# A change to a kernel

A Trainium2 kernel in raw Bass. Each change is traced through the code before it is run; then its result is given, and at the end why.

## The inputs

From the reference program:

~~~python
D_MODEL = 2048
BATCH = 1
SEQ = 512
DEPTH = 1
DEC_BATCH = 8
DEC_SEQ = 8
PAST_LEN = 4096
PAGE_SIZE = 128
H_RET = 4
DK_RET = 128
DV_RET = 256
H_GLA = 4
DK_GLA = 128
DV_GLA = 256
GLA_RANK = 16
GLA_TEMP = 16.0
D_MIX = H_RET * DV_RET + H_GLA * DV_GLA
CHUNK = 64
ROPE_BASE = 10000.0
PEER_HEADS = 8
PEER_NKEYS = 128
PEER_DQ = 256
PEER_TOPK = 16
PEER_BLOCK = 128
N_EXPERTS = PEER_NKEYS * PEER_NKEYS
EPS = 1e-6
IN_SPLITS = (H_RET * DK_RET, H_RET * DK_RET, H_RET * DV_RET, H_RET * DV_RET,
             H_GLA * DK_GLA, H_GLA * DK_GLA, H_GLA * DV_GLA, H_GLA * DV_GLA, GLA_RANK)
D_IN = sum(IN_SPLITS)
IN_CUTS = tuple(int(c) for c in np.cumsum(IN_SPLITS)[:-1])
kernel_name = "hymba_retnet_gla_peer_step"
_drawn_inputs = setup_inputs
def setup_inputs(seed: int = 0) -> dict:
    key = jax.random.key(seed)
    ks = jax.random.split(key, 20)
    n = jax.random.normal
    f32 = jnp.float32
    return {
        "x_prompt": n(ks[0], (BATCH, SEQ, D_MODEL), f32),
        "x_sample": n(ks[1], (DEC_BATCH, DEC_SEQ, D_MODEL), f32),
        "state_ret": 0.5 * n(ks[2], (DEPTH, DEC_BATCH, H_RET, DK_RET, DV_RET), f32),
        "state_gla": 0.5 * n(ks[3], (DEPTH, DEC_BATCH, H_GLA, DK_GLA, DV_GLA), f32),
        "w_norm_mix": 1.0 + 0.01 * n(ks[4], (DEPTH, D_MODEL), f32),
        "w_in": n(ks[5], (DEPTH, D_MODEL, D_IN), f32) * D_MODEL ** -0.5,
        "w_gla_a2": n(ks[6], (DEPTH, GLA_RANK, H_GLA * DK_GLA), f32) * GLA_RANK ** -0.5,
        "b_gla_a": 0.1 * n(ks[7], (DEPTH, H_GLA * DK_GLA), f32),
        "gn_ret_w": 1.0 + 0.01 * n(ks[8], (DEPTH, H_RET, DV_RET), f32),
        "gn_ret_b": 0.01 * n(ks[9], (DEPTH, H_RET, DV_RET), f32),
        "gn_gla_w": 1.0 + 0.01 * n(ks[10], (DEPTH, H_GLA, DV_GLA), f32),
        "w_out": n(ks[11], (DEPTH, D_MIX, D_MODEL), f32) * D_MIX ** -0.5,
        "w_norm_ffn": 1.0 + 0.01 * n(ks[12], (DEPTH, D_MODEL), f32),
        "w_pq": n(ks[13], (DEPTH, D_MODEL, PEER_HEADS * PEER_DQ), f32) * D_MODEL ** -0.5,
        "sub_keys1": n(ks[14], (DEPTH, PEER_HEADS, PEER_NKEYS, PEER_DQ // 2), f32) * (PEER_DQ // 2) ** -0.5,
        "sub_keys2": n(ks[15], (DEPTH, PEER_HEADS, PEER_NKEYS, PEER_DQ // 2), f32) * (PEER_DQ // 2) ** -0.5,
        "u_tab": n(ks[16], (DEPTH, N_EXPERTS, D_MODEL), f32) * D_MODEL ** -0.5,
        "v_tab": 0.5 * n(ks[17], (DEPTH, N_EXPERTS, D_MODEL), f32),
        "w_norm_final": 1.0 + 0.01 * n(ks[18], (D_MODEL,), f32),
    }
def setup_inputs(seed=0):
    import zlib
    import numpy as np
    out = dict(_drawn_inputs(seed))
    spreads = {}
    factors = {'gn_ret_w': 131.441,
     'gn_ret_b': 123.162,
     'gn_gla_w': 130.406,
     'w_norm_final': 182.834,
     'w_norm_ffn': 34.981}
    for name, (base, spread) in spreads.items():
        noise = np.random.default_rng([zlib.crc32(name.encode()), seed]).standard_normal(out[name].shape)
        drawn = base * np.exp(spread * noise) if base else spread * noise
        out[name] = __import__('jax').numpy.asarray(drawn.astype(out[name].dtype))
    for name, factor in factors.items():
        out[name] = (out[name] * factor).astype(out[name].dtype)
    return out
~~~

## The kernel

This version passes the check below. Parts that the changes do not touch are left out, as marked.

~~~python
# ... lines 1 to 3 stand in the diff
from concourse import mybir
F32 = mybir.dt.float32
F32R = mybir.dt.float32r
U32 = mybir.dt.uint32
ALU = mybir.AluOpType
ACT = mybir.ActivationFunctionType
AX = mybir.AxisListType
P = 128
D = 2048
KT = D // P
SEQ, NSEQ, LSEQ = 512, 8, 8
NSMP = NSEQ * LSEQ
TILES = SEQ // P + 1
PTILES = TILES - 1
TP = TILES * P
PAST = 4096
EPS = 1e-6
H, DK, DV = 4, 128, 256
RANK, TEMP = 16, 16.0
PROJ = 2 * (2 * H * DK + 2 * H * DV)
NB = 512
KQ = 4
QR, KR, VR, GR, QG, KG, VG, GG = 0, 512, 1024, 2048, 3072, 3584, 4096, 5120
SUB, BLK = 8, 32
LOG_A_MIN = -20.0
EXP_MAX = 80.0
HEADS, NKEYS, TOPK, DQ = 8, 128, 16, 128
HK = HEADS * TOPK
# ... lines 32 to 39 left out
NGATHER = HK + HK // 2
# ... lines 41 to 50 left out
class Steps:
    def __init__(self, eng, sem):
        self.eng, self.sem, self.base, self.n, self.offset = eng, sem, 0, 0, 0
# ... lines 54 to 59 left out
        self.base, self.n = base + self.offset, 0
def tile_rows(t):
    return P if t < PTILES else NSMP
def bcast(ap, axis, count):
    shape = list(ap.shape)
    shape.insert(axis, count)
    return ap.unsqueeze(axis).broadcast_to(shape)
class Alloc:
    def __init__(self, nc, ctx, name):
        self.nc, self.ctx, self.name, self.sems = nc, ctx, name, []
        ctx.callback(self.clear)
    def clear(self):
        for sem in self.sems:
            self.nc.gpsimd.sem_clear(sem)
        self.nc.all_engine_barrier()
    def sb(self, name, shape, dt=F32):
        return self.ctx.enter_context(self.nc.sbuf_tensor(f"{self.name}_{name}", shape, dt))
    def ps(self, name, shape):
        return self.ctx.enter_context(self.nc.psum_tensor(f"{self.name}_{name}", shape, F32))
    def sem(self, name):
        self.sems.append(self.ctx.enter_context(self.nc.semaphore(f"{self.name}_{name}")))
        return self.sems[-1]
    def gpsimd_dma_sem(self, name):
        return self.nc.alloc_semaphore(f"{self.name}_{name}")
def newton_rsqrt(nc, dve, out, mean, root, tmp):
# ... lines 85 to 89 left out
    dve.wait()
    dve(nc.vector.tensor_scalar(tmp, tmp, -0.5, 1.5, ALU.mult, ALU.add))
    dve.wait()
# ... lines 93 to 99 stand in the diff
        a = Alloc(nc, ctx, name)
        if dense is None:
# ... lines 102 to 118 stand in the diff
        if w_col_dram is not None:
            w_col = a.sb("w_col", [P, KT])
            ss, mean, root, rstd, tmp = (a.sb(s, [P, TILES]) for s in ("ss", "mean", "root", "rstd", "tmp"))
            w_col_in, squared, meaned, rooted, normed, dstep = (
                a.sem(s) for s in ("w_col_in", "squared", "meaned", "rooted", "normed", "dstep"))
        if late:
            junk, halved = a.sb("junk", [P, D]), a.sem("halved")
        if row is not None:
            row_stored = a.gpsimd_dma_sem("row_stored")
        if small is not None:
            sraw = X[1][:]
            shi, slo = (w[0][:].rearrange("p k n -> p (k n)") for w in (whi, wlo))
            half = [turn[0][:].rearrange("p a b -> p (a b)"), turn[1][:, 0, :]]
            spread = [turn[2][0:RANK, t, :] for t in range(PTILES)] + [turn[1][0:RANK, 1, 0:NSMP]]
            sstage, slow = junk[0:RANK, 0:SEQ + NSMP], junk[0:RANK, D // 2:D // 2 + NSMP]
# ... lines 134 to 137 left out
        if residual is not None:
            rstep, squared = a.sem("rstep"), a.sem("squared")
# ... lines 140 to 162 left out
        def _(sp):
            def load_x(t):
                wait(sp, turned, 4 * (t - 1))
                if late:
                    wait(sp, squared, t - 1)
                if row is not None and t > 1 and t % 2 == 0:
                    sp.wait_ge(row_stored, 16)
                R = tile_rows(t)
                sp.dma_start(X[t % 2][0:R, :], src[t * P:t * P + R, :]).then_inc(x_in[t % 2], 16)
# ... lines 172 to 179 stand in the diff
            load(0, 3)
            for t in range(2, TILES):
                load_x(t)
            if small is not None:
                sp.wait_ge(turned, 4 * PTILES)
                sp.wait_ge(squared, PTILES)
                sp.dma_start(sraw, small[0].rearrange("p k n -> p (k n)")).then_inc(small_in, 16)
# ... lines 187 to 192 stand in the diff
                pool.wait_ge(normed, 1)
                pool.dma_start(row[0], X[0][:]).then_inc(row_stored, 16)
                pool.wait_ge(normed, TILES)
                for x in range(2):
                    pool.dma_start(row[1, x * NSMP:(x + 1) * NSMP, :], X[PTILES % 2][0:NSMP, :]).then_inc(row_stored, 16)
                pool.wait_ge(row_stored, 48)
        @block.scalar
        def _(act):
            def root_of_mean(t):
                R, at = tile_rows(t), slice(t, t + 1)
                nc.scalar.activation(junk[0:R, :], X[t % 2][0:R, :], ACT.Square, accum_out=ss[0:R, at]).then_inc(squared, 1)
                act.wait_ge(meaned, t + 1)
                nc.scalar.activation(root[0:R, at], mean[0:R, at], ACT.Sqrt).then_inc(rooted, 1)
            def split_rows_hi(t, b):
                g, R = 4 * t + b, tile_rows(t)
                act.wait_ge(turned, g + 1)
# ... lines 209 to 218 left out
            def split_hi(blk, q):
                act.wait_ge(raw_in[q], 16 * (blk + 1))
                if q < KQ - 1:
                    wait(act, unit_done, (KQ - 1) * (blk - 1) + q + 1)
                else:
                    wait(act, bank_done, TILES * blk)
                nc.scalar.copy(whi[q][:], raw[q][:]).then_inc(hi_done, 1)
            def load_residual(blk, t):
                R = tile_rows(t)
                act.dma_start(resid[t][0:R, :], residual[t * P:t * P + R, bass.ds(blk * NB, NB)]).then_inc(resid_in[t], 16)
            def evacuate(blk, t):
# ... lines 230 to 243 left out
                act.dma_start(dst[t * P:(t + 1) * P, bass.ds(blk * NB, NB)], stage[t][:]).then_inc(stored[t], 16)
                if residual is not None:
                    nc.scalar.activation(resid[t][:], stage[t][:], ACT.Square,
                                         accum_out=squares[:, blk, t:t + 1]).then_inc(squared, 1)
                    act.wait_ge(squared, TILES * blk + t + 1)
                    if blk < blocks - 1:
                        load_residual(blk + 1, t)
            if ident_dram is not None:
                act.dma_start(ident[:], ident_dram).then_inc(ident_in, 16)
            if w_col_dram is not None:
                act.dma_start(w_col[:], w_col_dram).then_inc(w_col_in, 16)
# ... lines 255 to 267 stand in the diff
                root_of_mean(0)
            for t in range(1, TILES):
                for b in range(4):
                    split_rows_hi(t, b)
                if late:
                    act.wait_ge(x_in[t % 2], 16 * (t // 2 + 1))
# ... lines 274 to 276 left out
            evacuate(0, PTILES)
            def block(blk):
                for q in range(1, KQ):
# ... lines 280 to 285 left out
            if small is not None:
                act.wait_ge(small_in, 16)
                act.wait_ge(unit_done, (KQ - 1) * (blocks - 1) + 1)
                nc.scalar.copy(shi, sraw).then_inc(small_hi, 1)
                act.wait_ge(small_done, 1)
                nc.scalar.copy(sstage[:, 0:SEQ], half[0][0:RANK, :]).then_inc(small_copied, 1)
                nc.scalar.copy(slow, half[1][0:RANK, NSMP:P]).then_inc(small_copied, 1)
                act.wait_ge(small_copied, 2)
                act.wait_ge(small_scaled, 2)
                act.dma_start(small[1], sstage).then_inc(small_stored, 16)
# ... lines 296 to 301 left out
        def _(vec):
            dve = Steps(vec, dstep) if w_col_dram is not None else None
            def norm_late(t):
                R, at = tile_rows(t), slice(t, t + 1)
                vec.wait_ge(squared, t + 1)
                nc.vector.tensor_scalar(mean[0:R, at], ss[0:R, at], 1.0 / D, EPS, ALU.mult, ALU.add).then_inc(meaned, 1)
# ... lines 308 to 311 left out
            def norm_all():
                dve(nc.vector.tensor_reduce(ss[:], squares[:].rearrange("p b t -> p t b"), AX.X, ALU.add))
                dve.wait()
                nc.vector.tensor_scalar(mean[:], ss[:], 1.0 / D, EPS, ALU.mult, ALU.add).then_inc(meaned, 1)
# ... lines 316 to 318 left out
            def scale(t):
                R, at = tile_rows(t), slice(t, t + 1)
                vec.wait_ge(x_in[t % 2], 16 * (t // 2 + 1))
                nc.vector.tensor_scalar(X[t % 2][0:R, :], X[t % 2][0:R, :], rstd[0:R, at], None, ALU.mult).then_inc(normed, 1)
# ... lines 323 to 335 left out
            def split_lo(blk, q):
                vec.wait_ge(hi_done, KQ * blk + q + 1)
                nc.vector.tensor_tensor(wlo[q][:], raw[q][:], whi[q][:].bitcast(F32), ALU.subtract).then_inc(lo_done, 1)
# ... lines 339 to 397 left out
            if small is not None:
# ... lines 399 to 406 left out
                nc.vector.tensor_tensor(sstage[:, SEQ:SEQ + NSMP], half[1][0:RANK, 0:NSMP], slow, ALU.add).then_inc(small_summed, 1)
# ... lines 408 to 414 left out
        def _(pe):
            def turn_rows(t, b):
                g, R = 4 * t + b, tile_rows(t)
                if b == 0:
                    if scaled:
                        pe.wait_ge(normed, t + 1)
                    else:
                        pe.wait_ge(x_in[t % 2], 16 * (t // 2 + 1))
# ... lines 423 to 426 left out
                ins.then_inc(turned, 1)
            def products(blk, q, t):
                if q == 0:
                    wait(pe, staged, TILES * (blk - 1) + t + 1)
                for k in range(ks):
                    kk = q * ks + k
                    first, end = kk == 0, kk == KT - 1
# ... lines 434 to 443 left out
            def steady(blk):
                for q in range(KQ):
                    if small is not None and isinstance(blk, int) and q == KQ - 1:
                        small_products()
                    pe.wait_ge(lo_done, KQ * blk + q + 1)
# ... lines 449 to 464 left out
            if ident_dram is not None:
# ... lines 466 to 468 left out
            for t in range(TILES):
                for q in range(KQ):
# ... lines 471 to 475 left out
            middle(pe, steady)
            steady(blocks - 1)
# ... lines 478 to 484 stand in the diff
        a = Alloc(nc, ctx, name)
        qk_r = a.sb("qk_r", [P, 8, DK])
        v_r = a.sb("v_r", [P, H, DV])
        g_r = a.sb("g_r", [P, H * DV])
        qk_g = a.sb("qk_g", [P, 8, DK])
        v_g = a.sb("v_g", [P, H, DV])
# ... lines 491 to 513 stand in the diff
        rb = a.sb("rb", [P, 8, DK // 2])
        kd, kd_s = a.sb("kd", [P, H, DK]), a.sb("kd_s", [NSMP, H, DK])
        qT = a.sb("qT", [P, H, P])
# ... lines 517 to 537 left out
        klr, klr_s = a.sb("klr", [P, H, DK]), a.sb("klr_s", [NSMP, H, DK])
        qc_s = a.sb("qc_s", [P, H, NSMP])
        sdec, sdec_s = a.sb("sdec", [P, H]), a.sb("sdec_s", [P, H, NSEQ])
        S8 = [a.sb(f"S8_{s}", [P, NSEQ, DV]) for s in range(2)]
        qm = a.sb("qm", [P, NSEQ * (NSMP + LSEQ)])
        km = a.sb("km", [NSMP, NSEQ, DK])
        tr = [a.ps(f"tr{b}", [P, 4, P]) for b in range(2)]
        sc = a.ps("sc", [P, 4 * P])
        op = [a.ps(f"o{b}", [P, 2, DV]) for b in range(2)]
        st = [a.ps(f"st{b}", [P, 2, DV]) for b in range(2)]
# ... lines 548 to 555 stand in the diff
        (z_made, z_log, la_made, args_made, decays_made, g_turned, g_weighted, g_scored, g_masked, g_out, g_read, kl_turned,
         kl_copied, g_squared, g_silu, g_mixed) = (a.sem(s) for s in (
             "z_made", "z_log", "la_made", "args_made", "decays_made", "g_turned", "g_weighted", "g_scored", "g_masked",
             "g_out", "g_read", "kl_turned", "kl_copied", "g_squared", "g_silu", "g_mixed"))
# ... lines 560 to 567 stand in the diff
        block = ctx.enter_context(nc.Block())
        def rows(t):
            return NSMP if t == SMP else P
        def front(t):
            return 0 if t == SMP else t + 1
        def heads_at(t):
            return (None, None) if t == PTILES - 1 else (2 * front(t), 2 * front(t) + 1)
        st_order, sums_order = [], []
        for t in [SMP] + list(range(PTILES)):
# ... lines 577 to 589 left out
        def seg(t, kind):
            R = rows(t)
            G = R // BLK
            size = {"D": H * G * 4 * BLK, "O1": H * BLK, "O2": 2 * H * BLK, "O3": 3 * H * BLK,
                    "Q8": H * R, "QO": 3 * H * BLK, "QC": H * R, "KL": H * R}
            at = 0
            for k, n in size.items():
                if R == NSMP and k in ("O1", "O2", "O3", "QO"):
                    continue
                if k == kind:
# ... lines 600 to 606 stand in the diff
                flat = buf[:].rearrange("p a b -> p (a b)") if len(buf.shape) == 3 else buf[:]
                R = rows(t)
                sp.dma_start(flat[0:R, :], proj[t * P:t * P + R, col:col + 1024]).then_inc(sem, 16)
# ... lines 610 to 625 left out
                wait(sp, g_mixed, t)
                part(g_g, g_g_in, t, GG)
# ... lines 628 to 635 stand in the diff
            load_qk_r(0)
            for g in range(2):
# ... lines 638 to 641 left out
            for n in range(3):
                sp.dma_start(gnb[:, n, :], gn[n].partition_broadcast(P)).then_inc(norm_in, 16)
            load_qk_r(1)
            load_vg_g(0)
            for t in range(1, PTILES):
                load_vg_r(t)
                load_qk_g(t)
# ... lines 649 to 654 stand in the diff
            sp.dma_start(new_states[0][1].rearrange("h d v -> d h v"), S_g[:]).then_inc(final_out, 16)
            sp.wait_ge(final_out, 32)
        @block.gpsimd
        def _(pool):
            def move_in(n):
                s, group, h = n % 2, n // H, n % H
                wait(pool, s8_out[s], 16 * (n // 2))
                pool.dma_start(S8[s][:], states[group][:, h].rearrange("b d v -> d b v")).then_inc(s8_in[s], 16)
            def move_out(n):
                s, group, h = n % 2, n // H, n % H
                pool.wait_ge(st_used, st_at["head", n, 1] + 1)
                pool.dma_start(new_states[1][group][:, h].rearrange("b d v -> d b v"), S8[s][:]).then_inc(s8_out[s], 16)
                if n + 2 < 2 * H:
# ... lines 668 to 677 stand in the diff
                               out_s[group][:].rearrange("p h v -> p (h v)")).then_inc(s_mix_stored, 16)
            pool.wait_ge(z_log, 1)
# ... lines 680 to 684 left out
            for t in range(PTILES):
# ... lines 686 to 694 left out
                    store_samples(0)
                store_r(t + 1)
# ... lines 697 to 705 stand in the diff
            def copy_qk(t):
                n, cols = front(t), slice(0, rows(t))
# ... lines 708 to 731 left out
            def squares(t):
# ... lines 733 to 796 left out
        def _(vec):
            d = Steps(vec, dstep)
            tt, mult, sub = nc.vector.tensor_tensor, ALU.mult, ALU.subtract
# ... lines 800 to 806 left out
            def rotate(t):
# ... lines 808 to 810 left out
                x1, x2 = qk_r[0:R, :, 0:64], qk_r[0:R, :, 64:128]
# ... lines 812 to 849 left out
            def decay_args(t):
# ... lines 851 to 856 left out
                D = seg(t, "D").rearrange("p (b s j) -> p b s j", s=4, j=BLK)
# ... lines 858 to 878 left out
            def weigh(t):
# ... lines 880 to 883 left out
                D = seg(t, "D").rearrange("p (b s j) -> p b s j", s=4, j=BLK)
                qs, ks = tr[0][:, :, cols], tr[1][:, :, cols]
# ... lines 886 to 901 left out
                tt(h3(seg(t, "KL")), h3(seg(t, "KL")), ks, mult).then_inc(g_weighted, 1)
# ... lines 903 to 931 left out
            def mask_head(k):
# ... lines 933 to 938 left out
                q, ks = ((qdT_s[:, h, :], kd_s[:, h, :]), (qc_s[:, h, :], klr_s[:, h, :]))[group]
                wait(vec, o_made, k)
                diagonal = qm[:].rearrange("p (b x) -> p b x", x=NSMP + LSEQ)[:, :, 0:LSEQ]
# ... lines 942 to 948 stand in the diff
                vec.wait_ge(o_made, k + 1)
                for pair in range(2):
# ... lines 951 to 966 left out
            def var_r(t):
# ... lines 968 to 984 left out
                tt(var[0:R, :], var[0:R, :], tmp[0:R, :], ALU.add).then_inc(var_made, 1)
            def var_g(t):
                R = rows(t)
                vec.wait_ge(g_squared, PTILES if t == SMP else t + 1 + (t == PTILES - 1))
# ... lines 989 to 994 left out
            def finish_r(t):
# ... lines 996 to 998 left out
                if t != SMP:
                    wait(vec, r_mix_stored, 16 * t)
# ... lines 1001 to 1011 left out
                if t == 0:
                    vec.wait_ge(norm_in, 48)
# ... lines 1014 to 1017 left out
                if t == SMP:
                    vec.wait_ge(s_silu, 1)
                    tt(o, o, g_s[0][:], mult).then_inc(s_mixed, 1)
                else:
                    vec.wait_ge(r_silu, t + 1)
                    tt(o, o, g_r[:], mult).then_inc(r_mixed, 1)
# ... lines 1024 to 1093 left out
        def _(pe):
# ... lines 1095 to 1128 left out
            def score_g(t):
# ... lines 1130 to 1132 left out
                D = seg(t, "D").rearrange("p (h g s j) -> p h g s j", h=H, s=4, j=BLK)
# ... lines 1134 to 1194 left out
            def states_head(k, half):
                pe.wait_ge(k_masked, k + 1)
# ... lines 1197 to 1230 left out
def constants():
# ... lines 1232 to 1235 left out
    rope = np.stack([np.cos(ang.astype(np.float64)), np.sin(ang.astype(np.float64))], 1)
    rope = rope.reshape(TILES, P, 2, DK // 2).transpose(1, 0, 2, 3)
# ... lines 1238 to 1248 left out
    ok_s, mask_rs, qdec_s, kdec_s = masks(LSEQ, NSEQ)
    keep = np.ones((P, H, P))
    keep[:, :, 0] = 0
    keep_s = np.ones((P, H * NSEQ, LSEQ))
    keep_s[:, :, 0] = 0
    seq = np.arange(NSMP)[None, :] // LSEQ == np.arange(NSEQ)[:, None]
    out = dict(ident=np.eye(P), rope=rope, mask_r=mask_r, mask_rs=mask_rs, qdec=qdec, qdec_s=qdec_s, kdec=kdec,
               kdec_s=kdec_s, causal=ok, causal_s=ok_s, keep=keep.reshape(P, -1), keep_s=keep_s.reshape(P, -1),
# ... lines 1257 to 1262 stand in the diff
        self.raw = [a.sb(f"raw{s}", [P, KT, P]) for s in range(2)]
        self.hi = [a.sb(f"whi{s}", [P, KT, P], F32R) for s in range(2)]
        self.lo = [a.sb(f"wlo{s}", [P, KT, P], F32R) for s in range(2)]
        self.raw_in = [a.sem(f"raw_in{s}") for s in range(2)]
        self.hi_done, self.lo_done, self.done = a.sem("hi_done"), a.sem("lo_done"), a.sem("unit_done")
    def widen(self, a):
        for s in range(2, U_RAW):
            self.raw.append(a.sb(f"raw{s}", [P, KT, P]))
            self.raw_in.append(a.sem(f"raw_in{s}"))
    def turn_to(self, first, per):
        self.first, self.per = first, per
    def all_done(self, m):
        return self.first + self.per * m
    def slot(self, n, s):
        return n % U_RAW if isinstance(n, int) and n < NKEYS else s
    def load(self, eng, n, s, table, at):
        wait(eng, self.lo_done, n + 1 - U_RAW if isinstance(n, int) and n < NKEYS else n - 1)
        s = self.slot(n, s)
        eng.dma_start(self.raw[s][:].rearrange("p a b -> p (a b)"),
                      table[bass.ds(at, 1)].rearrange("a p x -> (a p) x")).then_inc(self.raw_in[s], 16)
    def split_hi(self, act, n, s):
        raw = self.slot(n, s)
        act.wait_ge(self.raw_in[raw], filled(n, s))
        wait(act, self.done, self.all_done(n - self.first - 1))
        self.nc.scalar.copy(self.hi[s][:], self.raw[raw][:]).then_inc(self.hi_done, 1)
# ... lines 1288 to 1303 left out
    at = bass.ds(c, 1)
    sp.dma_start(big[0][:, 0:CH * ND], hidden[at].rearrange("c p a t -> (c p) (a t)")).then_inc(w_in, 16)
    sp.dma_start(big[1][:, 0:CH * ND], G[at].rearrange("c p g a t -> (c p) (g a t)")).then_inc(w_in, 16)
def experts_hidden(nc, name, c, ident, un, big, w_in, u_units, v_units, h_hi, h_lo, hidden, queries, keys, u_rows, h_rows, h_weight, expert_ids, dots, gates0, G):
# ... lines 1308 to 1310 left out
    B, groups = 4, ND // 4
    starts, steps = [0, 8, 16, 32, 48], [1, 1, 2, 2, 2]
# ... lines 1313 to 1322 stand in the diff
                return t, (n - starts[t]) // steps[t]
        return None, None
    def gate_groups(n):
        if not first_gate <= n < after_gates:
            return range(0)
        at, of = n - first_gate, after_gates - first_gate
        return range(groups * at // of, groups * (at + 1) // of)
    with ExitStack() as ctx:
        a = Alloc(nc, ctx, name)
# ... lines 1332 to 1334 left out
        h_row = [a.sb(f"h_row{n}", [P, D]) for n in range(2)]
        row = [a.sb(f"row{s}", [P, D]) for s in range(U_ROWS)]
# ... lines 1337 to 1349 left out
        top, gate = a.sb("top", [P, HEADS, TOPK]), a.sb("gate", [P, HEADS, TOPK])
# ... lines 1351 to 1362 left out
        keys_in, q_in, const_in, turned, q_copied, scored, s_copied, found, exps_in, exps = (
            a.sem(x) for x in ("keys_in", "q_in", "const_in", "turned", "q_copied", "scored", "s_copied", "found", "exps_in", "exps"))
# ... lines 1365 to 1370 left out
        row_in = [a.gpsimd_dma_sem(f"row_in{s}") for s in range(U_ROWS)]
        block = ctx.enter_context(nc.Block())
        @block.sync
        def _(sp):
# ... lines 1375 to 1379 left out
            def load_q(t):
                wait(sp, turned, 4 * t)
# ... lines 1382 to 1388 left out
            sp.dma_start(iota[:], c["iota"]).then_inc(const_in, 16)
            for n in range(2):
                sp.dma_start(h_row[n][:], h_rows[n]).then_inc(const_in, 16)
# ... lines 1392 to 1686 left out
class Gathers:
    def __init__(self, nc, a, table, expert_ids, per):
        self.nc, self.table, self.ids, self.per = nc, table, expert_ids, per
        self.row = [a.sb(f"row{s}", [P, D]) for s in range(ROWS)]
        self.id = [a.sb(f"id{j}", [P, 1], U32) for j in range(per)]
        self.row_in = [a.gpsimd_dma_sem(f"row_in{s}") for s in range(ROWS)]
        self.ids_set, self.row_used, self.carried = a.sem("ids_set"), a.sem("row_used"), a.sem("gather_carried")
# ... lines 1694 to 1705 left out
    mult = ALU.mult
# ... lines 1707 to 1863 left out
def finish(nc, name, ident, sums, w_row, acc, accg, X, y):
    with ExitStack() as ctx:
        a = Alloc(nc, ctx, name)
        X = {0: accg[0], 1: X, 2: a.sb("x2", [P, D]), 3: a.sb("x3", [P, D]), PTILES: accg[1]}
# ... lines 1868 to 1871 left out
        loaded = [a.sem(f"loaded{t}") for t in (2, 3)]
        w_in, turned, summed, squared, meaned, rooted, done, stored, dstep, half_added, moved = (
            a.sem(s) for s in ("w_in", "turned", "summed", "squared", "meaned", "rooted", "done", "stored",
# ... lines 1875 to 1878 left out
        def _(sp):
            sp.dma_start(W[:], w_row.partition_broadcast(P)).then_inc(w_in, 16)
            for t in (2, 3):
                sp.dma_start(X[t][:], sums[t * P:(t + 1) * P, :]).then_inc(loaded[t - 2], 16)
            for n, t in enumerate(order):
                R = tile_rows(t)
                sp.wait_ge(done, n + 1)
                sp.dma_start(y[t * P:t * P + R, :], X[t][0:R, :]).then_inc(stored, 16)
            sp.wait_ge(stored, 16 * TILES)
        @block.tensor
        def _(pe):
            for t in range(1, PTILES):
                for b in range(4):
# ... lines 1892 to 1895 left out
                    ins.then_inc(turned, 1)
        @block.scalar
        def _(act):
            def square(n, t):
# ... lines 1900 to 1904 left out
                wait(act, squared, n)
                nc.scalar.activation(junk[0:R, :], X[t][0:R, :], ACT.Square, accum_out=ss[0:R, at]).then_inc(squared, 1)
# ... lines 1907 to 1913 left out
        def _(vec):
            v, d = nc.vector, Steps(vec, dstep)
            def add(t):
                if t == PTILES:
                    vec.wait_ge(moved, 1)
                    v.tensor_tensor(X[t][0:NSMP, :], X[t][0:NSMP, :], half[:], ALU.add).then_inc(summed, 1)
                    return
                if t > 1:
                    vec.wait_ge(loaded[t - 2], 16)
                for b in range(4):
                    g = 4 * (t - 1) + b
                    vec.wait_ge(turned, g + 1)
                    x = X[t][:, 512 * b:512 * (b + 1)].rearrange("p (k f) -> p k f", k=4)
                    v.tensor_tensor(x, x, bank[g % 8][:], ALU.add).then_inc(half_added, 1)
            def norm(n):
                t = order[n]
                R, at = tile_rows(t), slice(n, n + 1)
                vec.wait_ge(squared, n + 1)
                v.tensor_scalar(mean[0:R, at], ss[0:R, at], 1.0 / D, EPS, ALU.mult, ALU.add).then_inc(meaned, 1)
# ... lines 1933 to 1937 left out
                v.scalar_tensor_tensor(X[t][0:R, :], X[t][0:R, :], rstd[0:R, at], W[0:R, :], ALU.mult,
# ... lines 1939 to 1943 left out
def build(nc, x, w, consts, keys, tables, states, outs):
    def scratch(name, shape):
        return nc.dram_tensor(name, shape, F32, kind="Internal").ap()
    proj, alr = scratch("proj", (TP, PROJ)), scratch("alr", (RANK, SEQ + NSMP))
    mix, sums = scratch("mix", (TP, D)), scratch("sums", (TP, D))
    queries, h_rows = scratch("queries", (TP, D)), scratch("h_rows", (2, P, D))
    hidden, G = scratch("hidden", (NCH, P, CH, ND)), scratch("gate_mat", (NCH, P, NG, CH, GT))
    with ExitStack() as ctx:
# ... lines 1952 to 1960 stand in the diff
            project(nc, "queries", ident, None, sums, w["pq"], queries, w_col_dram=w["norm_ffn_cols"], squares=squares, row=h_rows,
                    dense=dense)
            shared = Alloc(nc, ctx, "units")
            un, big, w_in = Units(nc, shared), [shared.sb(f"big{n}", [P, NKEYS * GT]) for n in range(2)], shared.sem("w_in")
            experts_hidden(nc, "hidden", consts, ident, un, big, w_in, tables["u_units"], tables["v_units"], *dense, hidden, queries, keys, tables["u_rows"], h_rows,
                           w["norm_ffn"], expert_ids, dots, gates0, G)
        acc, accg = sb("acc", [P, KT, ND]), [sb(f"accg{x}", [P, D]) for x in range(2)]
        X, early = sb("sums1", [P, D]), shared.sem("sums_early")
        outputs(nc, "outputs", un, big, w_in, tables["v_units"], hidden, G, tables["v_rows"], expert_ids, dots, acc, accg, sums, X, early)
        finish(nc, "finish", ident, sums, w["norm_final"], acc, accg, X, outs["y"])
def kernel(**inputs):
    import concourse.bacc as bacc
    from concourse.bass_utils import run_bass_kernel_spmd
# ... lines 1974 to 1980 left out
        return nc.dram_tensor(name, shape, F32, kind="ExternalOutput").ap()
# ... lines 1982 to 1986 left out
    alr = np.zeros((D, P), np.float32)
# ... lines 1988 to 2009 left out
    consts = {k: put(f"const_{k}", a) for k, a in constants().items()}
    states = (put("state_ret", g["state_ret"][0]), put("state_gla", g["state_gla"][0]))
    outs = {
# ... lines 2013 to 2022 left out
~~~

## The check

Each version is built for the chip and then run in the instruction-level simulator with its race detector on. The run must end, and the outputs must be finite and agree with the reference within bounds. A version can fail by a data race, a semaphore race, a deadlock, NaN or inf, wrong values, a read of memory that it has not written, or a refusal by the build. The simulator fills memory that was never written with NaN and refuses most reads of bytes that still belong to an earlier tile.

## Change 1, to the kernel above

~~~diff
--- before.py
+++ after.py
@@ -1,3 +1,4 @@
+import math
 from contextlib import ExitStack
 import numpy as np
 import concourse.bass as bass
@@ -93,7 +94,7 @@
     dve(nc.vector.tensor_tensor(out, out, tmp, ALU.mult))
     dve.wait()
 def project(nc, name, ident, ident_dram, src, w_dram, dst, w_col_dram=None, late=False, squares=None, row=None, small=None,
-            residual=None, dense=None):
+            residual=None, dense=None, first=None, ahead=None):
     blocks, ks = w_dram.shape[0], KT // KQ
     scaled = squares is not None and residual is None
     with ExitStack() as ctx:
@@ -102,17 +103,18 @@
             hi, lo = (a.sb(f"rows_{p}", [P, KT, cols], F32R) for p, cols in (("hi", TP), ("lo", SEQ)))
         else:
             hi, lo = (a.sb(f"rows_{p}", [P, KT, cols], F32R) for p, cols in (("hi", 2 * P), ("lo", P)))
-        raw = [a.sb(f"raw{s}", [P, ks, NB]) for s in range(KQ)]
+        raw = [first.raw if first is not None and s == 0 else a.sb(f"raw{s}", [P, ks, NB]) for s in range(KQ)]
         whi = [a.sb(f"whi{s}", [P, ks, NB], F32R) for s in range(KQ)]
         wlo = [a.sb(f"wlo{s}", [P, ks, NB], F32R) for s in range(KQ)]
         stage = [a.sb(f"stage{t}", [P, NB]) for t in range(TILES)]
         low_half = a.sb("low_half", [NSMP, NB])
-        X = [a.sb(f"x{s}", [P, D]) for s in range(2)]
+        x0 = ahead.x0 if ahead is not None else first.x if first is not None else a.sb("x0", [P, D])
+        X = [x0, a.sb("x1", [P, D])]
         acc = [a.ps(f"acc{t}", [P, NB]) for t in range(TILES)]
         turn = [a.ps(f"turn{b}", [P, 4, P]) for b in range(3)]
-        raw_in = [a.sem(f"raw_in{s}") for s in range(KQ)]
+        raw_in = [first.raw_in if first is not None and s == 0 else a.sem(f"raw_in{s}") for s in range(KQ)]
         stored = [a.sem(f"stored{t}") for t in range(TILES)]
-        x_in = [a.sem(f"x_in{s}") for s in range(2)]
+        x_in = [first.x_in if first is not None and s == 0 else a.sem(f"x_in{s}") for s in range(2)]
         hi_done, lo_done, unit_done, bank_done, staged, low_copied, zeroed = (
             a.sem(s) for s in ("hi_done", "lo_done", "unit_done", "bank_done", "staged", "low_copied", "zeroed"))
         ident_in, turned, rows_hi, rows_lo = (a.sem(s) for s in ("ident_in", "turned", "rows_hi", "rows_lo"))
@@ -172,8 +174,9 @@
             def load(blk, q):
                 wait(sp, lo_done, KQ * (blk - 1) + q + 1)
                 sp.dma_start(raw[q][:], w_dram[blk, q]).then_inc(raw_in[q], 16)
-            load_x(0)
-            load(0, 0)
+            if first is None:
+                load_x(0)
+                load(0, 0)
             load(0, 1)
             load_x(1)
             load(0, 2)
@@ -187,6 +190,10 @@
             with sp.Fori(1, blocks) as blk:
                 for q in range(KQ):
                     load(blk, q)
+            if ahead is not None:
+                sp.wait_ge(turned, 4 * TILES)
+                sp.wait_ge(squared, TILES)
+                ahead.load(sp)
         if row is not None:
             @block.gpsimd
             def _(pool):
@@ -255,13 +262,13 @@
             if scaled:
                 act.wait_ge(meaned, 1)
                 nc.scalar.activation(root[:], mean[:], ACT.Sqrt).then_inc(rooted, 1)
-            if residual is not None:
-                for t in range(TILES):
-                    load_residual(0, t)
             act.wait_ge(zeroed, 1)
             split_hi(0, 0)
             for b in range(4):
                 split_rows_hi(0, b)
+            if residual is not None:
+                for t in range(TILES):
+                    load_residual(0, t)
             for q in range(1, KQ):
                 split_hi(0, q)
             if late:
@@ -478,7 +485,7 @@
 def evacuate_all(blk, tile):
     for t in range(TILES):
         tile(blk, t)
-def mixer(nc, name, c, ident, proj, alr_dram, w_a2, gn, states, new_states, mix):
+def mixer(nc, name, c, ident, proj, alr_dram, mc, gn, states, new_states, mix, follow):
     W = 4 * P
     SMP = PTILES
     with ExitStack() as ctx:
@@ -491,23 +498,15 @@
         g_g = a.sb("g_g", [P, H * DV])
         v_s = [a.sb(f"v_s{g}", [NSMP, H, DV]) for g in range(2)]
         g_s = [a.sb(f"g_s{g}", [NSMP, H * DV]) for g in range(2)]
-        rope = a.sb("rope", [P, TILES, 2, DK // 2])
+        rope, wa2, kdec_s, keep_s = mc.rope, mc.a2, mc.kdec_s, mc.keep_s
+        qdec_s, mask_rs, causal_s, seq_rows = mc.qdec_s, mc.mask_rs, mc.causal_s, mc.seq_rows
         mask_r = a.sb("mask_r", [P, H, P])
-        mask_rs = a.sb("mask_rs", [NSMP, H, NSMP])
         qdec = a.sb("qdec", [P, H, P])
-        qdec_s = a.sb("qdec_s", [P, H, NSMP])
         kdec = a.sb("kdec", [P, H])
-        kdec_s = a.sb("kdec_s", [NSMP, H])
         causal = a.sb("causal", [P, P])
-        causal_s = a.sb("causal_s", [NSMP, NSMP])
         keep = a.sb("keep", [P, W])
-        keep_s = a.sb("keep_s", [P, H * NSMP])
-        seq_rows = a.sb("seq_rows", [NSMP, NSEQ])
         gnb = a.sb("gnb", [P, 3, H * DV])
-        wa2 = a.sb("wa2", [RANK + 1, H * DK])
         alr = a.sb("alr", [RANK + 1, SEQ + NSMP])
-        consts_s = [(wa2, w_a2), (rope, c["rope"]), (kdec_s, c["kdec_s"]), (keep_s, c["keep_s"]),
-                    (qdec_s, c["qdec_s"]), (mask_rs, c["mask_rs"]), (causal_s, c["causal_s"]), (seq_rows, c["seq_rows"])]
         consts = [(keep, c["keep"]), (kdec, c["kdec"]), (qdec, c["qdec"]), (mask_r, c["mask_r"]), (causal, c["causal"])]
         rot = a.sb("rot", [P, 8, DK])
         ra = a.sb("ra", [P, 8, DK // 2])
@@ -548,8 +547,9 @@
         zo = a.ps("zo", [P, W])
         qk_r_in, v_r_in, g_r_in, qk_g_in, v_g_in, g_g_in, smp_in = (
             a.sem(f"{n}_in") for n in ("qk_r", "v_r", "g_r", "qk_g", "v_g", "g_g", "smp"))
-        const_s_in, const_in, norm_in, alr_in, ones_set, zeros_set = (
-            a.sem(s) for s in ("const_s_in", "const_in", "norm_in", "alr_in", "ones_set", "zeros_set"))
+        const_s_in, n_consts_s = mc.loaded, len(mc.sources)
+        const_in, norm_in, alr_in, ones_set, zeros_set = (
+            a.sem(s) for s in ("const_in", "norm_in", "alr_in", "ones_set", "zeros_set"))
         (rotated, k_decayed, r_turned, r_copied, q_decayed, r_scored, r_masked, r_out, r_read, r_silu, r_mixed) = (
             a.sem(s) for s in ("rotated", "k_decayed", "r_turned", "r_copied", "q_decayed", "r_scored", "r_masked", "r_out",
                                "r_read", "r_silu", "r_mixed"))
@@ -560,8 +560,8 @@
         st_made, st_used, var_made, root_made, s_silu, s_mixed = (
             a.sem(s) for s in ("st_made", "st_used", "var_made", "root_made", "s_silu", "s_mixed"))
         o_made, o_copied, q_masked, k_masked = (a.sem(s) for s in ("o_made", "o_copied", "q_masked", "k_masked"))
-        r_mix_stored, g_mix_stored, s_mix_stored = (
-            a.gpsimd_dma_sem(f"{n}_mix_stored") for n in ("r", "g", "s"))
+        r_mix_stored, g_mix_stored, s_mix_stored, mix0_stored = (
+            a.gpsimd_dma_sem(f"{n}_mix_stored") for n in ("r", "g", "s", "first"))
         s8_in = [a.gpsimd_dma_sem(f"s8_in{s}") for s in range(2)]
         s8_out = [a.gpsimd_dma_sem(f"s8_out{s}") for s in range(2)]
         final_out, dstep, astep = a.sem("final_out"), a.sem("dstep"), a.sem("astep")
@@ -600,7 +600,7 @@
                     return dec[front(t) % 2][:, at:at + n]
                 at += n
             return at
-        n_consts_s, n_consts = len(consts_s), len(consts)
+        n_consts = len(consts)
         @block.sync
         def _(sp):
             def part(buf, sem, t, col):
@@ -628,8 +628,6 @@
             sp.wait_ge(ones_set, 1)
             sp.dma_start(alr[0:RANK, :], alr_dram).then_inc(alr_in, 16)
             load_qk_r(SMP)
-            for tile_, src in consts_s:
-                sp.dma_start(tile_[:], src).then_inc(const_s_in, 16)
             load_qk_g(SMP)
             for tile_, src in consts:
                 sp.dma_start(tile_[:], src).then_inc(const_in, 16)
@@ -649,6 +647,9 @@
                 if t + 1 < PTILES:
                     load_qk_r(t + 1)
                 load_vg_g(t)
+            sp.wait_ge(mix0_stored, 32)
+            follow.load_rows(sp, mix)
+            follow.load_weights(sp)
             sp.wait_ge(st_used, st_at["ret", PTILES - 1] + 1)
             sp.dma_start(new_states[0][0].rearrange("h d v -> d h v"), S_r[:]).then_inc(final_out, 16)
             sp.wait_ge(st_used, st_at["gla", PTILES - 1] + 1)
@@ -668,10 +669,10 @@
                     move_in(n + 2)
             def store_r(t):
                 pool.wait_ge(r_mixed, t + 1)
-                pool.dma_start(mix[t * P:(t + 1) * P, 0:1024], out[:, 0, :]).then_inc(r_mix_stored, 16)
+                pool.dma_start(mix[t * P:(t + 1) * P, 0:1024], out[:, 0, :]).then_inc(r_mix_stored if t > 0 else mix0_stored, 16)
             def store_g(t):
                 pool.wait_ge(g_mixed, t + 1)
-                pool.dma_start(mix[t * P:(t + 1) * P, 1024:2048], out[:, 1, :]).then_inc(g_mix_stored, 16)
+                pool.dma_start(mix[t * P:(t + 1) * P, 1024:2048], out[:, 1, :]).then_inc(g_mix_stored if t > 0 else mix0_stored, 16)
             def store_samples(group):
                 pool.wait_ge(s_mixed, group + 1)
                 pool.dma_start(mix[SEQ:SEQ + NSMP, group * 1024:(group + 1) * 1024],
@@ -697,9 +698,10 @@
                 move_out(y)
             for s in range(2):
                 pool.wait_ge(s8_out[s], 16 * H)
-            pool.wait_ge(r_mix_stored, 16 * PTILES)
-            pool.wait_ge(g_mix_stored, 16 * PTILES)
+            pool.wait_ge(r_mix_stored, 16 * (PTILES - 1))
+            pool.wait_ge(g_mix_stored, 16 * (PTILES - 1))
             pool.wait_ge(s_mix_stored, 32)
+            pool.wait_ge(mix0_stored, 32)
         @block.scalar
         def _(act):
             step = Steps(act, astep)
@@ -942,7 +944,7 @@
                 nc.vector.tensor_copy(diagonal, q.rearrange("p (b i) -> p b i", i=LSEQ)).then_inc(q_masked, 1)
                 if k > 0:
                     vec.wait_ge(st_made, st_at["head", k - 1, 1] + 1)
-                tt(km[:], bcast(ks, 1, NSEQ), bcast(seq_rows[:], 2, DK), mult).then_inc(k_masked, 1)
+                tt(km[:], bcast(ks, 1, NSEQ), bcast(seq_rows, 2, DK), mult).then_inc(k_masked, 1)
             def step_head(k, half):
                 group, h = k // H, k % H
                 vec.wait_ge(st_made, st_at["head", k, half] + 1)
@@ -1257,6 +1259,35 @@
                seq_cols=np.broadcast_to(seq[None], (P, NSEQ, NSMP)), seq_rows=seq.T,
                iota=np.broadcast_to(np.arange(P)[None], (P, P)))
     return {k: np.ascontiguousarray(v, dtype=f) for k, v in out.items()}
+class MixerConstants:
+    def __init__(self, a, c, w_a2):
+        self.x0, at = a.sb("x0", [P, D]), 0
+        views = []
+        for R, shape in ((RANK + 1, (H * DK,)), (P, (TILES, 2, DK // 2)), (NSMP, (H,)), (P, (H * NSMP,)), (P, (H, NSMP)),
+                         (NSMP, (H, NSMP)), (NSMP, (NSMP,)), (NSMP, (NSEQ,))):
+            view = self.x0[0:R, at:at + math.prod(shape)]
+            at += math.prod(shape)
+            names = "abc"[0:len(shape)]
+            if len(shape) > 1:
+                view = view.rearrange(f"p ({' '.join(names)}) -> p {' '.join(names)}", **dict(zip(names, shape)))
+            views.append(view)
+        self.a2, self.rope, self.kdec_s, self.keep_s, self.qdec_s, self.mask_rs, self.causal_s, self.seq_rows = views
+        self.sources = [(self.a2, w_a2), (self.rope, c["rope"]), (self.kdec_s, c["kdec_s"]), (self.keep_s, c["keep_s"]),
+                        (self.qdec_s, c["qdec_s"]), (self.mask_rs, c["mask_rs"]), (self.causal_s, c["causal_s"]),
+                        (self.seq_rows, c["seq_rows"])]
+        self.loaded = a.sem("loaded")
+    def load(self, sp):
+        for tile_, src in self.sources:
+            sp.dma_start(tile_, src).then_inc(self.loaded, 16)
+class FirstOperands:
+    def __init__(self, a, w_dram):
+        self.w_dram = w_dram
+        self.raw, self.x = a.sb("raw", [P, KT // KQ, NB]), a.sb("x", [P, D])
+        self.raw_in, self.x_in = a.sem("raw_in"), a.sem("x_in")
+    def load_weights(self, sp):
+        sp.dma_start(self.raw[:], self.w_dram[0, 0]).then_inc(self.raw_in, 16)
+    def load_rows(self, sp, src):
+        sp.dma_start(self.x[:], src[0:P, :]).then_inc(self.x_in, 16)
 class Units:
     def __init__(self, nc, a):
         self.nc, self.first, self.per = nc, 0, 1
@@ -1313,10 +1344,11 @@
     first_gate, after_gates = 64, NKEYS - 7
     order = [0, PTILES] + list(range(1, PTILES))
     def gathers(n):
-        spread = [(0, 0), (17, 0), (first_gate, 70), (NKEYS, NGATHER)]
+        spread = [(0, 0), (17, 0), (first_gate, 70), (NKEYS - 3, NGATHER)]
         for (n0, g0), (n1, g1) in zip(spread, spread[1:]):
             if n0 <= n < n1:
                 return range(g0 + (g1 - g0) * (n - n0) // (n1 - n0), g0 + (g1 - g0) * (n + 1 - n0) // (n1 - n0))
+        return range(0)
     def step_at(n):
         for t in range(TILES):
             if starts[t] <= n < starts[t] + 8 * steps[t] and (n - starts[t]) % steps[t] == 0:
@@ -1952,9 +1984,14 @@
         def sb(name, shape, dt=F32, on=ctx):
             return on.enter_context(nc.sbuf_tensor(name, shape, dt))
         ident, squares = sb("ident", [P, P]), sb("squares", [P, D // NB, TILES])
-        project(nc, "in_proj", ident, consts["ident"], x, w["in"], proj, w_col_dram=w["norm_mix"], late=True, small=(w["alr"], alr))
-        mixer(nc, "mixer", consts, ident, proj, alr, w["a2"], w["gn"], states, outs["states"], mix)
-        project(nc, "out_proj", ident, None, mix, w["out"], sums, squares=squares, residual=x)
+        with ExitStack() as early:
+            constants_in = MixerConstants(Alloc(nc, early, "ahead"), consts, w["a2"])
+            project(nc, "in_proj", ident, consts["ident"], x, w["in"], proj, w_col_dram=w["norm_mix"], late=True,
+                    small=(w["alr"], alr), ahead=constants_in)
+            with ExitStack() as over:
+                first = FirstOperands(Alloc(nc, over, "out_first"), w["out"])
+                mixer(nc, "mixer", consts, ident, proj, alr, constants_in, w["gn"], states, outs["states"], mix, first)
+                project(nc, "out_proj", ident, None, mix, w["out"], sums, squares=squares, residual=x, first=first)
         expert_ids, gates0, dots = sb("expert_ids", [P, NGATHER], U32), sb("gates0", [P, NGATHER]), sb("dots", [P, NGATHER])
         with ExitStack() as rows:
             dense = [rows.enter_context(nc.sbuf_tensor(f"dense_{p}", [P, KT, ND], F32R, side="right")) for p in ("hi", "lo")]
~~~

### Trace

1. Hunks in order.
 - `math` is imported.
 - `project` gains `first` and `ahead`. `raw[0]`, `X[0]`, `raw_in[0]` and `x_in[0]` may come from outside, and its first two loads are skipped under `first`.
 - At the end of SP's program, `ahead.load(sp)` follows waits on `turned` and `squared`.
 - `load_residual(0, t)` moves behind `split_hi(0, 0)` and `split_rows_hi(0, b)`.
 - `mixer` takes its sample constants as views of `mc.x0`, and `const_s_in` becomes `mc.loaded`.
 - A semaphore `mix0_stored` is added. SP waits for 32 on it, then loads the rows and weights for out_proj.
 - `store_r(0)` and `store_g(0)` increment `mix0_stored` instead of `r_mix_stored` and `g_mix_stored`. Pool's last waits drop to `16 * (PTILES - 1)`.
 - `seq_rows[:]` becomes `seq_rows`.
 - Two classes are added, the gather spread ends at `NKEYS - 3`, and `build` is nested in two ExitStacks.

2. Does the load of the constants overwrite `X[0]` of in_proj too early? There `X[0]` holds tiles 0, 2 and 4. `scaled` is false (`squares` is None), so the printed readers are PE's turns and ACT's Square. SP waits `turned` >= 20 and `squared` >= 5, which covers tile 4 on both. `sraw` is `X[1]`, a different buffer. Both counts come from producing instructions, so they mean completion.

3. Do the views fit and match? Elements per partition: 512 + 640 + 4 + 256 + 256 + 256 + 64 + 8 = 1996, against 2048 in `x0`. Partition counts 17, 128, 64, 128, 128, 64, 64, 64 are those of the removed tensors, and so are the shapes, with `keep_s` flat 256. The order of unpacking equals the order of the shapes. Eight sources give 128 on `loaded`, with `n_consts_s` = 8 as before. The semaphore is created in `early` and cleared only when `early` closes, after out_proj, so the barrier between in_proj and mixer does not lose increments.

4. Does out_proj still count correctly with borrowed semaphores? `load_rows` gives `x_in[0]` its 16 and `load_weights` gives `raw_in[0]` its 16. Tile 0 needs 16, tile 2 needs 32, tile 4 needs 48; SP's `load_x(2)` and `load_x(4)` supply the other two. `split_hi(0, 0)` needs `raw_in[0]` >= 16, and block 1 needs 32. The counts agree. `over` outlives out_proj, so the clear follows it.

5. Is space enough in out_proj, which now also carries the 8 KiB of `mc.x0`? Rows 40960 + 32768, raw/whi/wlo 98304, stage 10240, low_half 2048, X 16384, ident 512, squares 80 make 201296. With five residual tiles of 2048 (their allocation is left out) that is 211536, and 8192 more gives 219728. This is above the roughly 208 KiB (212992) that the Trainium skill's page on SBUF calls usable, and below the 224 KiB (229376) it calls active. The passing "queries" stage is a comparison. Two dense tensors at ND = 576 (the value is left out, 512 + 64 is the natural reading) take 73728. Rows 24576, raw/whi/wlo 98304 and stage, low_half and X 28672 bring 225280 before the small tensors. That stage builds today, so the bound in force appears to be above 219728. The mixer grows by about 16 KiB; its total cannot be formed because lines are left out. A refusal stays a lesser possibility.

6. Does SP's `sp.wait_ge(mix0_stored, 32)` order the read of `mix` rows 0 to 127? Both halves, columns 0:1024 and 1024:2048, add 16 each, and only those two DMAs use the semaphore, so 32 means both landed. The skill's DMA page says an intermediate value tells nothing; the full total is awaited here. SP has issued every tile load by then, so nothing that tile 0 needs stands behind this wait.

7. Who else waits on the semaphores that tile 0 no longer increments? Before the change `r_mix_stored` took 16 from each of tiles 0, 1, 2, 3. Now tile 0's 16 goes to `mix0_stored`. Pool's final wait was lowered to 48. But `finish_r` on Vector holds, untouched by any hunk:
 `if t != SMP:` / `wait(vec, r_mix_stored, 16 * t)`.
 It guards the reuse of `out[:, 0, :]`.

8. Run by hand, `r_mix_stored` starting at 0.
 - SMP: no such wait; the result goes to `s_mixed`.
 - t = 0: value 0, which is met. `tt(o, o, g_r[:], mult).then_inc(r_mixed, 1)` gives `r_mixed` = 1. Pool's `store_r(0)` passes `r_mixed` >= 1 and adds 16 to `mix0_stored`; `r_mix_stored` stays 0.
 - t = 1: Vector waits for `r_mix_stored` >= 16. The only increments left come from `store_r(1)`, `store_r(2)` and `store_r(3)`. `store_r(1)` begins with `pool.wait_ge(r_mixed, 2)`, and the second increment of `r_mixed` is issued by `finish_r(1)` itself, behind its wait.
 Vector waits for Pool and Pool waits for Vector.

9. Could something else release it? The body of the helper `wait` is left out. Its uses, such as `wait(sp, turned, 4 * (t - 1))`, show that it only needs to skip values at or below zero; at t = 1 the value is 16. The printed increments of `r_mix_stored` are those in `store_r`, and the semaphore is local to `mixer`. Nothing printed gives tile 1 its first 16. Even if t = 1 got past, t = 3 would need 48 before `store_r(3)`, with at most 32 available.

10. Is the matching wait of the GLA half affected? Its lines are left out; `g_mix_stored` lost the same 16, but nothing is concluded from unseen lines.

11. Remaining places. The moved residual loads stay on the ACT queue ahead of the first `evacuate`, and `resid_in[t]` keeps its counts. `gathers` now spreads its last groups over n from 64 to 124 and ends at `NGATHER`, so all 192 are covered, and `range(0)` answers later n. `bcast(seq_rows, 2, DK)` receives an AP, which offers `unsqueeze`.

12. Weighing. The cycle in step 8 does not depend on timing: every schedule reaches `finish_r(1)` with `r_mix_stored` at 0. Space could refuse the kernel earlier, but the comparison in step 5 speaks against that. The forecast is that the kernel builds, runs through in_proj and tile 0 of the mixer, and then stops for ever with Vector at `r_mix_stored` >= 16 and Pool at `r_mixed` >= 2.

Verdict before the run: it deadlocks (chance of passing: 3 in 100).

### Result

The version was refused by the build.

~~~text
AssertionError: ran out of SBUF while allocating tensor out_proj_resid1 (dt.float32[128, 512]); need 2048B, have 1280B (base=228064, top=229344)
  line 2054, in kernel: build(nc, put("x", x), w, consts, keys, tables, states, outs)
  line 1994, in build: project(nc, "out_proj", ident, None, mix, w["out"], sums, squares=squares, residual=x, first=first)
  line 142, in project: resid = [a.sb(f"resid{t}", [P, NB]) for t in range(TILES)]
  line 77, in sb: return self.ctx.enter_context(self.nc.sbuf_tensor(f"{self.name}_{name}", shape, dt))
~~~

## Trying a fix

`out_proj_resid1` needs 2048 B at base 228064, with top 229344. The four residual tiles still missing end at 236256, 6912 B too far. `early` spans out_proj, so `MixerConstants` keeps its 8192 B `x0` alive there, although only the mixer reads it. Out_proj must reuse those bytes; `X[1]` has the same shape and is loaded only after the mixer's closing barrier, whereas `X[0]` is prefetched while the constants are in use. Behind this waits the deadlock of steps 7 and 8: `mix0_stored` took tile 0's 16 from the count that `finish_r` awaits, likely in the GLA half too. The stores must count on their old semaphores again, and SP must await 16 on each, which keeps the prefetch and needs no left-out line.

~~~diff
--- before.py
+++ after.py
@@ -109,6 +109,6 @@
         stage = [a.sb(f"stage{t}", [P, NB]) for t in range(TILES)]
         low_half = a.sb("low_half", [NSMP, NB])
-        x0 = ahead.x0 if ahead is not None else first.x if first is not None else a.sb("x0", [P, D])
-        X = [x0, a.sb("x1", [P, D])]
+        x0 = first.x if first is not None else ahead.x0 if ahead is not None else a.sb("x0", [P, D])
+        X = [x0, ahead.x0 if first is not None else a.sb("x1", [P, D])]
         acc = [a.ps(f"acc{t}", [P, NB]) for t in range(TILES)]
         turn = [a.ps(f"turn{b}", [P, 4, P]) for b in range(3)]
@@ -191,5 +191,5 @@
                 for q in range(KQ):
                     load(blk, q)
-            if ahead is not None:
+            if ahead is not None and first is None:
                 sp.wait_ge(turned, 4 * TILES)
                 sp.wait_ge(squared, TILES)
@@ -561,6 +561,6 @@
             a.sem(s) for s in ("st_made", "st_used", "var_made", "root_made", "s_silu", "s_mixed"))
         o_made, o_copied, q_masked, k_masked = (a.sem(s) for s in ("o_made", "o_copied", "q_masked", "k_masked"))
-        r_mix_stored, g_mix_stored, s_mix_stored, mix0_stored = (
-            a.gpsimd_dma_sem(f"{n}_mix_stored") for n in ("r", "g", "s", "first"))
+        r_mix_stored, g_mix_stored, s_mix_stored = (
+            a.gpsimd_dma_sem(f"{n}_mix_stored") for n in ("r", "g", "s"))
         s8_in = [a.gpsimd_dma_sem(f"s8_in{s}") for s in range(2)]
         s8_out = [a.gpsimd_dma_sem(f"s8_out{s}") for s in range(2)]
@@ -648,5 +648,6 @@
                     load_qk_r(t + 1)
                 load_vg_g(t)
-            sp.wait_ge(mix0_stored, 32)
+            sp.wait_ge(r_mix_stored, 16)
+            sp.wait_ge(g_mix_stored, 16)
             follow.load_rows(sp, mix)
             follow.load_weights(sp)
@@ -670,8 +671,8 @@
             def store_r(t):
                 pool.wait_ge(r_mixed, t + 1)
-                pool.dma_start(mix[t * P:(t + 1) * P, 0:1024], out[:, 0, :]).then_inc(r_mix_stored if t > 0 else mix0_stored, 16)
+                pool.dma_start(mix[t * P:(t + 1) * P, 0:1024], out[:, 0, :]).then_inc(r_mix_stored, 16)
             def store_g(t):
                 pool.wait_ge(g_mixed, t + 1)
-                pool.dma_start(mix[t * P:(t + 1) * P, 1024:2048], out[:, 1, :]).then_inc(g_mix_stored if t > 0 else mix0_stored, 16)
+                pool.dma_start(mix[t * P:(t + 1) * P, 1024:2048], out[:, 1, :]).then_inc(g_mix_stored, 16)
             def store_samples(group):
                 pool.wait_ge(s_mixed, group + 1)
@@ -699,8 +700,7 @@
             for s in range(2):
                 pool.wait_ge(s8_out[s], 16 * H)
-            pool.wait_ge(r_mix_stored, 16 * (PTILES - 1))
-            pool.wait_ge(g_mix_stored, 16 * (PTILES - 1))
+            pool.wait_ge(r_mix_stored, 16 * PTILES)
+            pool.wait_ge(g_mix_stored, 16 * PTILES)
             pool.wait_ge(s_mix_stored, 32)
-            pool.wait_ge(mix0_stored, 32)
         @block.scalar
         def _(act):
@@ -1992,5 +1992,6 @@
                 first = FirstOperands(Alloc(nc, over, "out_first"), w["out"])
                 mixer(nc, "mixer", consts, ident, proj, alr, constants_in, w["gn"], states, outs["states"], mix, first)
-                project(nc, "out_proj", ident, None, mix, w["out"], sums, squares=squares, residual=x, first=first)
+                project(nc, "out_proj", ident, None, mix, w["out"], sums, squares=squares, residual=x, first=first,
+                        ahead=constants_in)
         expert_ids, gates0, dots = sb("expert_ids", [P, NGATHER], U32), sb("gates0", [P, NGATHER]), sb("dots", [P, NGATHER])
         with ExitStack() as rows:
~~~

Sharing `x0` as `X[1]` lowers every later base by 8192, so the residual tiles end at 228064, with 1280 B left, the total of the kernel before the change. `r_mix_stored` gives `finish_r(1)` its 16 again. SP's wait for 16 is safe because `store_r(1)` follows Vector's wait for the same 16. The GLA half likely has the matching wait, but its line is left out; that and other hidden faults of the change are the remaining risk. Chance of passing: 79 in 100.

The patched version passed the check.

The run confirms the space and the counts together in the simulator; it was not run on a chip. The patch cures both faults and gives up only the separate semaphore `mix0_stored`. No run tested the count hunks alone, and the GLA wait is a guess at left-out lines. "only the mixer reads it" is false: in_proj reads `x0` as `X[0]`. "The stores must count on their old semaphores again" is too strong: tile 0 could keep separate semaphores if the waits on the old counts were changed to match.

## Why change 1 failed

Where no `side="right"` tensor is alive, as in out_proj, tensors alive together in a partition must end at or below the `top` that the allocator's message gives. Before the change the printed outer buffers alive in out_proj were only `ident` and `squares`, and with them its 211536 bytes fitted with 1280 to spare. The change kept the 8192 bytes of `mc.x0` alive there as well, which makes 219728. The message's base is 16528 above the printed tensors, likely the 16 KiB descriptor scratch of the Trainium skill's SBUF page plus 144 unexplained bytes. For the counts, by the printed code: when increments move to another semaphore, every wait on the old one whose count included them must get them back or be changed to match.

On a chip. The build refuses this version, so no program exists and nothing reaches a chip.

The trace in hindsight. Step 5 went wrong. Its sum of 219728 was right and exceeded the 212992 it quoted as usable, yet it concluded that "the bound in force appears to be above 219728". That rested on 225280 for the "queries" stage, built on `ND` = 576, a value not printed. The message leaves about 212816, so a stage of 225280 cannot fit; the guess should have been dropped in favour of the sum and the stated limit.

Step 12 leaned on that comparison, and its forecast that the kernel builds and then stops in the mixer was wrong.

The cycle of steps 7 and 8 is a second fault by the printed code, and no run showed it alone. The patched version does not have it, since `store_r` and `store_g` there increment `r_mix_stored` and `g_mix_stored` for every tile.

To carry over. When a change keeps a buffer alive through a later stage, add up that stage in bytes and compare it with the space left after the descriptor scratch. Do not set that sum aside because of another stage whose size rests on an unprinted constant.
